# A change to a kernel

A Trainium2 kernel in raw Bass. Each change is traced through the code before it is run; then its result is given, and at the end why.

## The inputs

From the reference program:

~~~python
D_MODEL = 1024
BATCH = 1
SEQ = 512
DEPTH = 1
GRID_W = 64
CTX_LEN = 256
EPS = 1e-6
N_MOD = 6
HG_HEADS = 8
HG_DK = 128
HG_DV = 128
HG_WIDTH = HG_HEADS * HG_DK
HG_CHUNK = 32
CONV_WIDTH = D_MODEL
CONV_K = 3
N_HEADS = 16
N_KV_HEADS = 4
HEAD_DIM = 64
GQA_GROUP = N_HEADS // N_KV_HEADS
ATTN_WIDTH = N_HEADS * HEAD_DIM
KV_WIDTH = N_KV_HEADS * HEAD_DIM
Q_BLOCK = 128
ROPE_THETA = 10000.0
ATTN_SCALE = HEAD_DIM ** -0.5
N_BRANCHES = 3
IN_SPLITS = (HG_WIDTH,) * 5 + (CONV_WIDTH,) * 3 + (ATTN_WIDTH, KV_WIDTH, KV_WIDTH) + (D_MODEL,) * N_BRANCHES
IN_WIDTH = 5 * HG_WIDTH + 3 * CONV_WIDTH + ATTN_WIDTH + 2 * KV_WIDTH + N_BRANCHES * D_MODEL
N_EXPERTS = 16
EXPERT_FF = 1024
CAPACITY_FACTOR = 2
CHUNK = 64
MIX_WIDTH = D_MODEL
POOL_WIDTH = MIX_WIDTH // 2
POOL_WINDOWS = (2, 4, 8, 16)
POOL_GROUPS = len(POOL_WINDOWS)
POOL_GROUP_DIM = POOL_WIDTH // POOL_GROUPS
DN_WIDTH = MIX_WIDTH - POOL_WIDTH
DN_HEADS = 4
DN_HEAD_DIM = DN_WIDTH // DN_HEADS
CONV_K_2 = 4
def setup_inputs(seed=0):
    out = dict(first_inputs(seed))
    for name, value in second_inputs(seed + 1).items():
        if name != "x":
            out[name + "_2"] = value
    return out
def setup_inputs(seed=0):
    import zlib
    import numpy as np
    out = dict(_drawn_inputs(seed))
    spreads = {}
    factors = {'ctx': 6.029,
     'c_ctx': 2.868,
     'hg_norm_g': 4.095,
     'q_norm_g': 8.0,
     'k_norm_g': 8.0,
     'dt_bias_2': 64.0,
     'dn_out_norm_g_2': 4.206,
     'norm_xattn_g_2': 8.0,
     'mem_norm_g_2': 8.0,
     'a_log_2': 8.0,
     'norm_mlp_g_2': 6.505}
    for name, (base, spread) in spreads.items():
        noise = np.random.default_rng([zlib.crc32(name.encode()), seed]).standard_normal(out[name].shape)
        drawn = base * np.exp(spread * noise) if base else spread * noise
        out[name] = jnp.asarray(drawn.astype(out[name].dtype))
    for name, factor in factors.items():
        out[name] = (out[name] * factor).astype(out[name].dtype)
    return out
~~~

## The kernel

This version passes the check below. Parts that the changes do not touch are left out, as marked.

~~~python
from contextlib import ExitStack
import numpy as np
import concourse.bass as bass
from concourse import mybir
F32 = mybir.dt.float32
I32 = mybir.dt.int32
ALU = mybir.AluOpType
ACT = mybir.ActivationFunctionType
AX = mybir.AxisListType.X
P = 128
D = 1024
KC = D // P
S = 512
C = 256
T = C + S
LT, CT_ = S // P, C // P
# ... lines 17 to 21 left out
NE, CAP = 16, 64
# ... lines 23 to 71 left out
CONST_COLS, CONST, CONST_HEAD, CONST_SMALL = layout()
def view(ap, offset, dims):
    return bass.AP(ap.tensor, ap.offset + offset, [tuple(ap.ap[0])] + [tuple(d) for d in dims])
def bcast(ap, n):
    return ap.unsqueeze(len(ap.shape)).to_broadcast(list(ap.shape) + [n])
def bmid(ap, n):
    return view(ap, 0, [(0, n), tuple(ap.ap[-1])])
# ... lines 79 to 84 left out
    def take(self, *dims):
        n = int(np.prod(dims))
        assert self.at + n <= self.hi, (self.at, n, self.hi)
        ap = self.arena[:, self.at:self.at + n]
        self.at += n
        if len(dims) == 2:
            ap = ap.rearrange("p (a b) -> p a b", a=dims[0])
        if len(dims) == 3:
            ap = ap.rearrange("p (a b c) -> p a b c", a=dims[0], b=dims[1])
        return ap
class WeightStream:
# ... lines 96 to 121 left out
    def load(self, eng, name, then=None, between={}):
        ph = self.phases[name]
        n = len(ph["units"])
        for u, (src, dst, _, _) in enumerate(ph["units"]):
# ... lines 126 to 131 left out
        if ph["iters"] > 1:
            with eng.Fori(1, ph["iters"]) as i:
                for u, (src, dst, _, _) in enumerate(ph["units"]):
# ... lines 135 to 140 left out
        pe.wait_ge(self.full[s], i * (16 * per) + (ph["full"][s] + 16 * (ph["slots"][:u].count(s) + 1)))
    def dst(self, name, u):
        return self.phases[name]["units"][u][1]
def mixed_block_kernel(nc, A, out):
    ctx = ExitStack()
    with ctx:
        sems = {}
        def sem(name):
            if name not in sems:
# ... lines 150 to 158 stand in the diff
            return sem(once_at[name][0])
        def await_once(eng, name):
            group, n = once_at[name]
            eng.wait_ge(sem(group), n)
        COLS = 53000
        arena = ctx.enter_context(nc.sbuf_tensor("arena", [P, COLS], F32))
        psum = ctx.enter_context(nc.psum_tensor("psum", [P, 8, BANK], F32))
        fix = Carve(arena, 0, 5230)
# ... lines 167 to 170 left out
        ident, ones, ones_half, rot = (const(n) for n in ("ident", "ones", "ones_half", "rot"))
        cos, sin, eps, slots = (const(n) for n in ("cos", "sin", "eps", "slots"))
# ... lines 173 to 175 left out
        silu_c = fix.take(KC, 2)
        mod = fix.take(48, 2)
        scale1 = fix.take(KC, 2)
        scale2 = fix.take(KC)
# ... lines 180 to 183 left out
        mix_columns = fix.take(2, P)
        N1, N2G, HGN, FIN1, CONV1, ADAB, CVEC, QN, KN, DNN = 0, 8, 16, 24, 32, 56, 104, 120, 121, 122
        MIXN, XN, MEMN, MLPN, FIN2, PSC, CONV2 = 0, 8, 16, 24, 32, 40, 44
        SH_A, SC_A, G_A, SH_F, SC_F, G_F = range(6)
        lo = 5230
        XT = Carve(arena, lo, lo + 4096).take(KC, S)
        lo += 4096
        HT_LO = lo
# ... lines 192 to 202 left out
        RING_LO = COLS - 16384
        UNIT_LO = COLS - 8192
        EXTRA = (lo, RING_LO)
# ... lines 206 to 227 left out
        rows2 = stage.take(P)
# ... lines 229 to 231 left out
        c_exp = stage.take(2 * KC)
# ... lines 233 to 266 left out
        def sp_setup_late(sp):
            assert sp_rows(sp, rows2, ROWS2, sem("rows2_in")) == N_ROWS2
# ... lines 269 to 283 left out
        def pe_setup(pe):
            pe.wait_ge(sem("consts_in"), 16)
            pe.wait_ge(sem("rows1_in"), 16 * N_ROWS1)
            pe.transpose(psum[:, 7, 0:123], rows1[0:123, :], ident[0:123, 0:123]).then_inc(once("rows1_turned"), 1)
# ... lines 288 to 291 left out
            pe.transpose(psum[:, 7, 128:128 + 92], rows2[0:92, :], ident[0:92, 0:92]).then_inc(once("rows_turned"), 1)
# ... lines 293 to 298 left out
        def dve_turn_tile(dve, t):
            at_ = (t * P + C) % T
            dve.wait_ge(sem("turned"), t + 1)
            dve.tensor_copy(HT[:, :, at_:at_ + P], turn_bank(t).rearrange("p (k n) -> p k n", k=KC)).then_inc(sem("turn_out"), 1)
        def dve_setup(dve):
            dve.memset(psum[:, 4:7, :], 0.0)
            dve.drain()
            await_once(dve, "rows1_turned")
# ... lines 307 to 310 left out
            await_once(dve, "c_exp")
# ... lines 312 to 315 left out
            dve.tensor_tensor(silu_c.rearrange("p k w -> p w k"), c_exp.rearrange("p (w k) -> p w k", w=2),
                              vec1[:, CVEC:CVEC + 16].rearrange("p (w k) -> p w k", w=2), ALU.mult)\
               .then_inc(once("silu_c"), 1)
            dve_turn_tile(dve, 1)
            await_once(dve, "rows_turned")
# ... lines 321 to 323 left out
        def act_unit_tile(act, t):
# ... lines 325 to 332 left out
            act.activation(x_unit[:, t, :], token_tile(t), ACT.Identity, scale=root).then_inc(sem("x_unit"), 1)
        def act_setup(act):
# ... lines 335 to 339 left out
            act.activation(c_exp, vec1[:, CVEC:CVEC + 16], ACT.Exp, scale=-1.0).then_inc(once("c_exp"), 1)
# ... lines 341 to 349 left out
        def pe_mod_first(pe, k):
            if k == 0:
                await_once(pe, "silu_c")
# ... lines 353 to 379 left out
        def dve_mod_add(dve, r):
            dve.wait_ge(sem("mod_turned"), r + 1)
            turned = psum[:, 7, :].rearrange("p (c j w) -> p c j w", c=4, j=4)
            bias = vec1[:, ADAB + 16 * r:ADAB + 16 * r + 16].rearrange("p (j c) -> p c j", j=4)
# ... lines 384 to 387 left out
        def dve_mod(dve):
# ... lines 389 to 407 left out
        NORMS = []
        def norm(src, dst, n, scale, shift, bank, work, ready, folded, squares=None, parts=1):
            NORMS.append(dict(src=src, dst=dst, n=n, scale=scale, shift=shift, bank=bank, work=work, ready=ready,
                              folded=folded, squares=dst if squares is None else squares, parts=parts))
            return len(NORMS) - 1
        def sums_until(m):
            return sum(z["parts"] for z in NORMS[:m])
        def folds(m):
            return sum(z["folded"] for j, z in enumerate(NORMS[:m]) if j != n_mix)
# ... lines 417 to 420 left out
        def act_square_chunk(act, m, k):
            z = NORMS[m]
            act.wait_ge(sem(z["ready"](k)[0]), z["ready"](k)[1])
            act.activation(z["squares"][:, k, :], z["src"][:, k, :], ACT.Square).then_inc(sem("squares"), 1)
        def act_root(act, m, bias=None):
            z = NORMS[m]
            r = z["work"][:, 0:z["n"]]
            act.wait_ge(sem("sums"), sums_until(m) + 1)
            act.activation(r, psum[:, z["bank"], 0:z["n"]], ACT.Ln, bias=eps if bias is None else bias, scale=1.0 / D)
            act.drain()
            act.activation(r, r, ACT.Exp, scale=-0.5).then_inc(sem("roots"), 1)
# ... lines 432 to 435 left out
        def dve_fold(dve, m, k):
            z = NORMS[m]
            dve.wait_ge(sem("squares"), KC * m + k + 1)
            dve.tensor_tensor(z["squares"][:, 0, :], z["squares"][:, 0, :], z["squares"][:, k, :], ALU.add)
            dve.drain()
            if k == KC - 2:
                dve.sem_inc(sem("folded"), 1)
        def pe_norm(pe, m):
            z = NORMS[m]
            chunks = (0, KC - 1) if z["folded"] else range(KC)
            if z["folded"]:
                pe.wait_ge(sem("folded"), folds(m) + 1)
            for k in chunks:
                pe.wait_ge(sem("squares"), KC * m + k + 1)
                mm = pe.matmul(psum[:, z["bank"], 0:z["n"]], ones, z["squares"][:, k, :], start=(k == 0), stop=(k == KC - 1))
            mm.then_inc(sem("sums"), 1)
        def dve_norm(dve, m):
            z = NORMS[m]
            r = z["work"][:, 0:z["n"]]
            dve.wait_ge(sem("roots"), sums_until(m) + 1)
            for k in range(KC):
                ins = dve.scalar_tensor_tensor(z["dst"][:, k, :], z["src"][:, k, :], z["scale"](k), r, ALU.mult, ALU.mult)
                if z["shift"] is None:
                    ins.then_inc(sem("normed"), 1)
# ... lines 460 to 463 left out
        def dve_shift(dve, z, k):
            dve.drain()
            dve.tensor_scalar(z["dst"][:, k, :], z["dst"][:, k, :], z["shift"](k), None, ALU.add).then_inc(sem("normed"), 1)
        def normed(eng, m, k):
            eng.wait_ge(sem("normed"), KC * m + k + 1)
        def dve_first(dve):
            for w, at_, end in ((0, C, T), (1, 0, C)):
                for k in range(KC):
                    dve.tensor_scalar(HT[:, k, at_:end], HT[:, k, at_:end], scale1[:, k, w:w + 1],
                                      mod[:, SH_A * KC + k, w:w + 1], ALU.mult, ALU.add).then_inc(sem("first_normed"), 1)
# ... lines 474 to 476 left out
            dve.sem_inc(once("ht_sums"), 1)
# ... lines 478 to 581 left out
        def act_hg_copy(act, i, g):
# ... lines 583 to 585 left out
            if is_first(i) and g == 0:
                act.activation(hq_o[:, 0:S], psum[:, 0, :], ACT.Copy)
                act.activation(hq_o[:, S:2 * S], psum[:, 1, :], ACT.Copy).then_inc(sem("hq_copied"), 1)
# ... lines 589 to 699 left out
        def act_turn_keys(act, i):
            act.wait_ge(sem("keys_turned"), i)
            for b in range(3):
                m = 4 if b < 2 else 2
                ins = act.activation(hw_kt[:, 4 * b:4 * b + m, :],
# ... lines 705 to 749 left out
        def pe_hg(pe):
# ... lines 751 to 813 left out
        def dve_hg(dve):
# ... lines 815 to 943 left out
        def dve_item_done(dve, n):
# ... lines 945 to 967 left out
            if what != "query":
                at_ = C if what == "lat" else 0
# ... lines 970 to 981 left out
        def act_swap(act, n):
            c, what = ITEMS[n]
            m, at_ = item_cols(n), C if what == "lat" else 0
            act.wait_ge(sem("swapped"), n + 1)
            for half in range(2):
                rows = slice(64 * half, 64 * half + 64)
                ins = act.activation(a_k[2 * c + 1 - half][rows, at_:at_ + m], psum[rows, item_bank(n), 0:m], ACT.Copy)
            ins.then_inc(sem("swap_out"), 1)
# ... lines 990 to 1009 left out
        def pe_tail(pe):
# ... lines 1011 to 1057 left out
        def dve_tail(dve):
# ... lines 1059 to 1107 left out
        def turned_copy(eng, s, half):
# ... lines 1109 to 1114 left out
            ins = eng.tensor_copy(dst, src) if half else eng.activation(dst, src, ACT.Copy)
            ins.then_inc(sem(f"turned_out_{half}"), 1)
# ... lines 1117 to 1128 left out
        def act_values(act, q):
            act.wait_ge(sem("weighted"), q + 1)
            act.activation(cT[:, q, :], psum[:, values_place(q), :], ACT.Copy).then_inc(sem("attended"), 1)
# ... lines 1132 to 1152 left out
        def pe_gate(pe, q, phase):
            u = unit_of_fill(q, 0)
            wa, wb = gate_weights(q)
            sums = gate_sums(q)
# ... lines 1157 to 1184 left out
        def act_gate_copy(act, q):
# ... lines 1186 to 1188 left out
            act.activation(gate_a, psum[:, 6, 0:HALF], ACT.Copy).then_inc(sem("gate_copied"), 1)
# ... lines 1190 to 1208 left out
        def act_gate(act, q):
# ... lines 1210 to 1215 left out
            act.activation(m, m, ACT.Exp, scale=-1.0).then_inc(sem("gate_out"), 2)
# ... lines 1217 to 1242 left out
        def pe_attn(pe):
# ... lines 1244 to 1276 left out
        def dve_attn(dve):
# ... lines 1278 to 1352 left out
        def pe_merge(pe):
            pe.wait_ge(sem("branch_out"), FILLED - 1)
            pe_values(pe, PAIRS_Q - 1)
            for n, (kind, c) in enumerate(MERGE):
# ... lines 1357 to 1365 left out
                if n == 2:
                    pe.wait_ge(sem("turn_out"), NT + KC)
                    await_once(pe, "ct_sums")
# ... lines 1369 to 1387 left out
        def act_merge(act):
            act_values(act, PAIRS_Q - 1)
            for n, (kind, c) in enumerate(MERGE):
# ... lines 1391 to 1394 left out
                act.activation(mg_a[n % 2], psum[:, 4 * (n % 2), 0:HALF], ACT.Copy).then_inc(sem("merge_copied"), 1)
                if kind == "g":
                    m = mg_gate[c % 2]
                    act.wait_ge(sem("merge_out"), n + 1)
                    if c >= 2:
                        act.wait_ge(sem("yt_sums"), c - 1)
                    act.activation(m, mg_o[n % 2], ACT.Exp, scale=-1.0)
                    act.drain()
                    act.activation(m, m, ACT.Ln, bias=ones[:, 0:1])
                    act.drain()
                    act.activation(m, m, ACT.Exp, scale=-1.0).then_inc(sem("gate_out"), 1)
                if kind == "o":
                    act_square_chunk(act, n_ffn, 2 * c)
# ... lines 1408 to 1414 stand in the diff
                dve.wait_ge(sem("attended"), 2 * q + 2)
                token_sums(dve, cT[:, 2 * q:2 * q + 2, :], ct_t[:, q])
            dve.sem_inc(once("ct_sums"), 1)
            for n, (kind, c) in enumerate(MERGE):
                o, pair = mg_o[n % 2], slice(2 * c, 2 * c + 2)
                dve.wait_ge(sem("merge_copied"), n + 1)
                if n >= 2 and MERGE[n - 2][0] == "g":
                    dve.wait_ge(sem("gate_out"), FILLED + MERGE[n - 2][1] + 1)
                recombine(dve, 4 * (n % 2), mg_a[n % 2], mg_u, o)
# ... lines 1424 to 1432 left out
                    dve.tensor_tensor(y, y, o.rearrange("p (e n) -> p e n", e=2), ALU.add)
                    dve.drain()
                    token_sums(dve, y, yt_t[:, c])
                    dve.sem_inc(sem("yt_sums"), 1)
                if kind == "o":
                    for e in range(2):
                        dve_stream(dve, 2 * c + e, o[:, e * S:e * S + S])
                    for k in ((), (1,), (2, 3))[c]:
# ... lines 1441 to 1446 stand in the diff
                for k in ((4, 5), (6,))[e]:
                    dve_fold(dve, n_ffn, k)
        def dve_stream(dve, k, branch):
            dve.scalar_tensor_tensor(XT[:, k, :], branch, g_a[:, k:k + 1], stream[:, k, :], ALU.mult, ALU.add)\
               .then_inc(sem("w_out_out"), 1)
        def sp_await_w_out(sp):
            sp.wait_ge(sem("w_out_out"), KC)
        QUADS = [(0, 0), (0, 1), (3, 1), (2, 0), (1, 0), (2, 1), (3, 0)]
        def pe_seven(pe, wa, wb, sums, x, t, base, first, last, ready=None):
            for q in range(KC // 2):
# ... lines 1457 to 1459 left out
                terms = [(wa[:, e, :], x[:, e, 0:HALF]), (wa[:, o, :], x[:, o, 0:HALF]), (wb[:, o, :], t[:, q, 3, :]),
                         (sums[0][:, q, :], t[:, q, 0, :]), (sums[1][:, q, :], t[:, q, 2, :]),
                         (sums[2][:, q, :], t[:, q, 1, :]), (sums[3][:, q, :], x[:, o, HALF:S])]
                for m, (w, v) in enumerate(terms):
                    b, c = QUADS[m]
                    mm = pe.matmul(psum[:, base + b, c * HALF:(c + 1) * HALF], w, v, start=(first and q == 0 and m in (0, 2, 3, 4)),
                                   stop=(last and q == KC // 2 - 1), skip_group_check=True)
            return mm
        def weight_sums(eng, wa, wb, sums, formed):
            a, b = (w.rearrange("p (k h) n -> p h k n", h=2) for w in (wa, wb))
            eng.tensor_tensor(sums[0], b[:, 0], b[:, 1], ALU.add)
            eng.tensor_tensor(sums[2], a[:, 0], b[:, 0], ALU.subtract)
            eng.drain()
            eng.tensor_tensor(sums[1], sums[0], a[:, 0], ALU.subtract)
# ... lines 1474 to 1487 left out
        def recombine(dve, base, a, u, o):
# ... lines 1489 to 1491 left out
            dve.tensor_tensor(u[:, HALF:HALF + S].rearrange("p (j n) -> p j n", j=2),
                              psum[:, base + 2, :].rearrange("p (j n) -> p j n", j=2), bmid(u[:, 0:HALF], 2), ALU.add)
# ... lines 1494 to 1497 left out
        def act_quad(act, g, base, a):
            if g >= 2:
                act.wait_ge(sem("quad_out"), g - 1)
            act.activation(a, psum[:, base, 0:HALF], ACT.Copy).then_inc(sem("quad_copied"), 1)
# ... lines 1502 to 1505 left out
        h2T = Carve(arena, HT_LO, HT_LO + 4096).take(KC, S)
        n_ffn = norm(XT, h2T, S, lambda k: scale2[:, k:k + 1], lambda k: mod[:, SH_F * KC + k, 0:1], 4,
                     Carve(arena, EXTRA[0], EXTRA[1]).take(S), lambda k: ("w_out_out", k + 1), True)
        h2tok = yT.rearrange("p k n -> p (k n)").rearrange("p (t d) -> p t d", t=LT)
        PAIRS = NE // 2
        pairwise = Carve(arena, EXTRA[0], EXTRA[0] + 4096)
        ex = Carve(arena, HT_LO, HT_LO + 6144)
        ys = [pairwise.take(D) for _ in range(2)]
        turned_hot = [pairwise.take(S) for _ in range(2)]
        hot = [pairwise.take(LT, P) for _ in range(2)]
        xs = [ex.take(KC, P) for _ in range(2)]
        whot = [ex.take(LT, P) for _ in range(2)]
        rt = Carve(arena, EXTRA[0] + 4096, RING_LO)
        router = rt.take(KC, NE)
# ... lines 1520 to 1571 stand in the diff
            dve.tensor_tensor(aff, aff, bcast(aff_st[:, :, 0], NE), ALU.subtract)
            dve.drain()
            dve.sem_inc(once("logits_shifted"), 1)
            await_once(dve, "aff_exp")
            dve.tensor_reduce(aff_st[:, :, 0], aff, AX, ALU.add)
            dve.drain()
            dve.reciprocal(aff_st[:, :, 1], aff_st[:, :, 0])
            dve.drain()
            dve.tensor_tensor(aff, aff, bcast(aff_st[:, :, 1], NE), ALU.mult)
            dve.drain()
            dve.sem_inc(once("affinity"), 1)
            await_once(dve, "aff_turned")
            work = [row_work[0:NE, :], row_b[0:NE, :]]
            dve.tensor_copy(work[0], psum[0:NE, 6, :])
            dve.drain()
            for r in range(CAP // 8):
                dve.max(top8[0:NE, r, :], work[r % 2])
                dve.drain()
                dve.match_replace(work[(r + 1) % 2], top8[0:NE, r, :], work[r % 2], -1.0)
                dve.drain()
            chosen = row_b[0:NE, :]
            dve.tensor_scalar(chosen, work[0], 0.0, None, ALU.is_lt)
            dve.drain()
            dve.tensor_tensor_scan(row_work[0:NE, :], chosen, chosen, 0.0, ALU.add, ALU.max)
            dve.drain()
            dve.tensor_tensor(row_work[0:NE, :], row_work[0:NE, :], chosen, ALU.mult)
            dve.drain()
            dve.tensor_scalar(row_a[0:NE, :], row_work[0:NE, :], 1.0, None, ALU.subtract).then_inc(once("slots_row"), 1)
            await_once(dve, "slots_turned")
# ... lines 1601 to 1603 left out
        def dve_hot(dve, i):
# ... lines 1605 to 1607 left out
            for t in range(LT):
                dve.tensor_tensor(hot[i % 2][:, t, :].rearrange("p (e c) -> p e c", e=2), bmid(slots, 2),
                                  bcast(slotT[:, t, 2 * i:2 * i + 2], CAP), ALU.is_equal)
            dve.drain()
            dve.sem_inc(sem("one_hot"), 1)
            for t in range(LT):
                dve.tensor_tensor(whot[i % 2][:, t, :].rearrange("p (e c) -> p e c", e=2),
                                  hot[i % 2][:, t, :].rearrange("p (e c) -> p e c", e=2),
                                  bcast(aff[:, t, 2 * i:2 * i + 2], CAP), ALU.mult)
            dve.drain()
            dve.sem_inc(sem("weighted_hot"), 1)
        def pe_gather(pe, i, half):
            if half == 0:
                pe.wait_ge(sem("one_hot"), i + 1)
            if i == 0:
                pe.wait_ge(sem("htok_out"), 8)
            if i >= 2:
                pe.wait_ge(sem("scatter_out"), KC * (i - 2) + 7 + half)
            for k in range(4):
                for t in range(LT):
                    mm = pe.matmul(psum[:, 6 + half, k * P:(k + 1) * P], h2tok[:, t, (4 * half + k) * P:(4 * half + k + 1) * P],
                                   hot[i % 2][:, t, :], start=(t == 0), stop=(t == LT - 1))
            mm.then_inc(sem("gathered"), 1)
# ... lines 1631 to 1638 stand in the diff
                pe.wait_ge(sem("gather_out"), 2 * (i + 1) + 1)
            else:
                pe.wait_ge(sem("scatter_out"), KC * (i - 1) + 7)
            for t in range(LT):
                mm = pe.transpose(psum[:, 6, t * P:(t + 1) * P], whot[i % 2][:, t, :], ident)
            mm.then_inc(sem("hot_turned"), 1)
        def act_hot_turn(act, i):
            act.wait_ge(sem("hot_turned"), i + 1)
            act.activation(turned_hot[i % 2], psum[:, 6, :], ACT.Copy).then_inc(sem("hot_out"), 1)
        def scatter_bank(i, n):
            return (6, 7, 0, 1, 2, 3, 6, 7)[n] if i == PAIRS - 1 else 6 + n % 2
        def pe_scatter(pe, i, n):
# ... lines 1651 to 1653 left out
            if n == 1 and i < PAIRS - 1:
                pe.wait_ge(sem("gather_out"), 2 * (i + 1) + 2)
# ... lines 1656 to 1688 left out
        def pe_experts(pe):
            pe_gather(pe, 0, 0)
            pe_gather(pe, 0, 1)
            for i in range(PAIRS):
                pe.wait_ge(sem("gather_out"), 2 * i + 2)
# ... lines 1694 to 1731 left out
        def act_experts(act):
            act_gather(act, 0)
            for i in range(PAIRS):
                done(act, "experts", 0, PAIR_UNITS * i + 7)
                act.activation(e_gate, banks(0), ACT.Silu).then_inc(sem("expert_silu"), 1)
                for half in range(2):
                    act.wait_ge(sem("hidden_turned"), 2 * i + half + 1)
                    act.activation(e_hidT[:, 4 * half:4 * half + 4, :], psum[:, half, :].rearrange("p (c t) -> p c t", c=4),
                                   ACT.Copy).then_inc(sem("hidden_out"), 1)
# ... lines 1741 to 1744 left out
                act.activation(ys[i % 2], banks(4), ACT.Copy).then_inc(sem("ys_out"), 1)
        def dve_experts(dve):
# ... lines 1747 to 1763 left out
        after = Carve(arena, HT_LO + 4096, HT_LO + 6144)
        mix_sum = after.take(S)
        FOLDED = KC - 2
        fin_root = X2[:, KC - 1, :]
        fin_weight = vec1[:, FIN1:FIN1 + KC]
        def dve_mix_weights(dve):
# ... lines 1770 to 1777 left out
            dve.sem_inc(once("mix_columns"), 1)
        def dve_mix_fold(dve, k):
            dve.wait_ge(sem("squares"), KC * n_mix + k + 1)
# ... lines 1781 to 1786 left out
            if k == FOLDED - 1:
                dve.sem_inc(once("mix_folded"), 1)
        def pe_mix_norm(pe):
            await_once(pe, "mix_columns")
            await_once(pe, "mix_folded")
            pe.matmul(psum[:, 4, :], ones, mix_sum, start=True, stop=False)
            for n in range(KC - FOLDED):
                k = FOLDED + n
                pe.wait_ge(sem("squares"), KC * n_mix + k + 1)
                mm = pe.matmul(psum[:, 4, :], mix_columns[:, n, :], X2[:, k, :], start=False, stop=(k == KC - 1))
            mm.then_inc(sem("sums"), 1)
# ... lines 1798 to 1801 left out
        def dve_fin_fold(dve):
# ... lines 1803 to 1805 left out
            dve.sem_inc(once("fin_folded"), 1)
        def pe_fin_sum(pe, bank):
            await_once(pe, "fin_folded")
            pe.matmul(psum[:, bank, :], ones, X2[:, 0, :], start=True, stop=True).then_inc(once("fin_sum"), 1)
        def act_fin_root(act, bank):
            await_once(act, "fin_sum")
            act.activation(fin_root, psum[:, bank, :], ACT.Ln, bias=eps, scale=1.0 / D)
            act.drain()
            act.activation(fin_root, fin_root, ACT.Exp, scale=-0.5).then_inc(once("fin_root"), 1)
        def dve_fin_scale(dve):
            await_once(dve, "fin_root")
# ... lines 1817 to 1820 left out
        n_mix = norm(XT, hm, S, lambda k: mix_gain[:, k:k + 1], None, 4, after.take(S),
# ... lines 1822 to 1843 left out
        def sp_small2(sp):
# ... lines 1845 to 1850 left out
            at_, n_ = CONST_COLS["counts"]
            sp.dma_start(counts.rearrange("p a b -> p (a b)"), A["const_table"][:, at_:at_ + n_]).then_inc(sem("pool_in"), 16)
        def product(pe, name, i, u, x, bank, n=S, m=None):
# ... lines 1854 to 1861 left out
        def pe_in2(pe):
# ... lines 1863 to 1867 left out
            mm.then_inc(once("rows2"), 1)
# ... lines 1869 to 1871 left out
            await_once(pe, "fin_root")
            pe_rows_spread(pe)
            await_once(pe, "spread_copied")
            await_once(pe, "columns_copied")
# ... lines 1876 to 1891 left out
        def pe_rows_spread(pe):
            await_once(pe, "row_sums")
# ... lines 1894 to 1896 left out
            mm.then_inc(once("spread"), 1)
# ... lines 1898 to 1901 left out
            mm.then_inc(once("columns"), 1)
        def pe_l2_sum(pe, m):
# ... lines 1904 to 1906 left out
            pe.matmul(psum[:, 6 + m % 2, :], ones, l2_sq[m % 2], start=True, stop=True).then_inc(sem("l2_sum"), 1)
# ... lines 1908 to 1912 left out
        def act_in2(act):
            act.wait_ge(sem("gates_in"), 48)
            await_once(act, "rows2")
# ... lines 1916 to 1918 left out
            act.activation(head_par[GATE, 0:1], head_par[GATE, 0:1], ACT.Exp).then_inc(once("dt_added"), 1)
# ... lines 1920 to 1924 left out
            act.activation(row_e[GATE, :], row_e[GATE, :], ACT.Ln, bias=ones[GATE, 0:1]).then_inc(once("row_ln"), 1)
            act_fin_root(act, 3)
            await_once(act, "spread")
            act.activation(d_gc.rearrange("p (h t) x -> p h (t x)", h=DNH), psum[:, 2:6, :], ACT.Copy).then_inc(once("spread_copied"), 1)
            await_once(act, "d_factors")
# ... lines 1930 to 1932 left out
            await_once(act, "differences")
            act.activation(flat(d_c), flat(d_c), ACT.Abs)
            act.drain()
            act.activation(flat(d_c), flat(d_c), ACT.Exp, scale=-1.0).then_inc(once("decays"), 1)
# ... lines 1937 to 1946 left out
        def act_qkv_copy(act, n):
# ... lines 1948 to 1950 left out
            act.activation(cv_x[n % 2], psum[:, 2 + n % 2, :], ACT.Copy).then_inc(sem("qkv_out"), 1)
# ... lines 1952 to 1956 left out
        def act_l2_root(act, m):
# ... lines 1958 to 1962 left out
            act.activation(l2_rt[m % 2], l2_rt[m % 2], ACT.Exp, scale=-0.5).then_inc(sem("l2_root"), 1)
        def dve_in2(dve):
# ... lines 1965 to 1967 left out
            await_once(dve, "dt_added")
            t, e, g = row_t[GATE, :], row_e[GATE, :], row_g[GATE, :]
            await_once(dve, "row_ln")
# ... lines 1971 to 1976 left out
            dve.sem_inc(once("row_sums"), 1)
            dve_pool(dve, 0)
            dve_fin_scale(dve)
            await_once(dve, "columns")
            for m in range(2):
                ins = dve.tensor_copy(d_cols[:, m].rearrange("p h t -> p t h"),
                                      psum[:, 7 - m, 0:HTN].rearrange("p (t h) -> p t h", t=LT))
            ins.then_inc(once("columns_copied"), 1)
            await_once(dve, "spread_copied")
# ... lines 1986 to 1989 left out
            dve.sem_inc(once("d_factors"), 1)
            dve.tensor_tensor(d_c, d_gc, bcast(gcol, P), ALU.subtract)
            dve.drain()
            dve.sem_inc(once("differences"), 1)
            for gi in range(1, 4):
                dve_pool(dve, gi)
            for n in range(8):
# ... lines 1997 to 1999 left out
                if n == 1:
                    await_once(dve, "decays")
# ... lines 2002 to 2113 left out
            mm.then_inc(sem("both"), 1)
# ... lines 2115 to 2127 left out
        def pe_new_values(pe, t):
            for h in range(DNH):
                m = h * LT + t
                mm = pe.matmul(psum[:, 4 + t % 2, h * P:(h + 1) * P], d_u[:, m, :], d_vb[:, m, :], start=(h == 0), stop=(t == 0),
                               skip_group_check=True)
            return mm
        def pe_dn(pe):
# ... lines 2135 to 2240 left out
                dve.wait_ge(sem("both"), DNH * (l - 1) + h + 1)
# ... lines 2242 to 2259 left out
        def dve_dn(dve):
# ... lines 2261 to 2276 left out
            dve.sem_inc(once("queries_out"), 1)
# ... lines 2278 to 2286 left out
            dve.sem_inc(once("q_decayed"), 1)
# ... lines 2288 to 2320 left out
        def dve_wout2(dve):
# ... lines 2322 to 2334 left out
        def pe_wout2(pe):
# ... lines 2336 to 2338 left out
            for u in range(4):
# ... lines 2340 to 2342 left out
                if u == 1:
                    for h in range(DNH):
                        pe.wait_ge(sem("dn_out"), LT)
                        pe.matmul(psum[:, 4 + h, :], ones, flat(head(d_c, h)), start=True, stop=True).then_inc(sem("dn_mean"), 1)
# ... lines 2347 to 2385 left out
        def pe_mem(pe):
            pe.wait_ge(sem("small_in"), 32)
# ... lines 2388 to 2397 left out
        def pe_xproj(pe):
# ... lines 2399 to 2419 left out
        def act_xproj(act):
            n = 0
            for name, dst in (("xk", lambda u: x_k[:, u, :]), ("xv", lambda u: x_v[:, :, u * P:(u + 1) * P])):
                for u in range(8):
# ... lines 2424 to 2427 left out
                    act.activation(dst(u), src, ACT.Copy).then_inc(sem("xproj_out"), 1)
# ... lines 2429 to 2433 left out
        def dve_norm_x(dve):
            z = NORMS[n_x]
            r = z["work"][:, 0:S]
            dve.wait_ge(sem("roots"), sums_until(n_x) + 1)
            for k in range(KC):
                dve.scalar_tensor_tensor(hx[:, k, :], X2[:, k, :], z["scale"](k), r, ALU.mult, ALU.mult)
# ... lines 2440 to 2443 left out
            dve.sem_inc(sem("normed"), KC)
        def dve_xq(dve):
# ... lines 2446 to 2450 left out
        def pe_xattn(pe):
# ... lines 2452 to 2484 left out
        def act_xattn(act):
            for s in range(18):
# ... lines 2487 to 2492 left out
                if s >= 2:
# ... lines 2494 to 2498 left out
                    act.activation(x_pt[j % 2][:, :, t * P:(t + 1) * P], psum[:, 4 + r % 2, 0:C].rearrange("p (m n) -> p m n", m=CT_),
                                   ACT.Copy).then_inc(sem("turned_out_0"), 1)
# ... lines 2501 to 2503 left out
        def act_xvalues(act, j):
            for c in range(2):
                act.wait_ge(sem("weighted"), PAIRS_Q + 2 * j + c + 1)
                act.activation(xoT[:, 2 * j + c, :], psum[:, 6 + c, :], ACT.Copy).then_inc(sem("attended"), 1)
        def dve_xattn(dve):
# ... lines 2509 to 2528 left out
        def pe_xo(pe):
            for j in XO_JOBS:
                pe_job(pe, j, 4)
        def act_xo(act):
            act.preload_act_table_set("natural_log_exp_and_others")
            for g, j in enumerate(XO_JOBS):
                act_job(act, j)
                act.wait_ge(sem("xo_out"), g + 1)
                for k in (2 * g, 2 * g + 1):
                    act.activation(hx[:, k, :], X2[:, k, :], ACT.Identity, scale=vec2[:, MLPN + k:MLPN + k + 1])\
                       .then_inc(sem("normed"), 1)
                for k in (2 * g, 2 * g + 1):
                    act_square_chunk(act, n_mlp, k)
        def dve_xo(dve):
# ... lines 2543 to 2556 left out
        def pe_mlp_sums(pe, part, base):
            z = NORMS[n_mlp]
            if part == 0:
                pe.wait_ge(sem("folded"), folds(n_mlp) + 1)
                pe.wait_ge(sem("squares"), KC * n_mlp + KC)
# ... lines 2562 to 2564 left out
            mm.then_inc(sem("sums"), 1)
        def act_mlp_root(act, part, base):
            r = work2[:, HALF * part:HALF * part + HALF]
            act.wait_ge(sem("sums"), sums_until(n_mlp) + part + 1)
            act.activation(r, psum[:, base + 1, HALF:S], ACT.Ln, bias=eps, scale=1.0 / D)
            act.drain()
            act.activation(r, r, ACT.Exp, scale=-1.0).then_inc(sem("roots"), 1)
# ... lines 2572 to 2574 left out
        for half in range(2):
            for name, srcs in ((f"up_{half}", [w_up2[16 * half + u] for u in range(16)]),
                               (f"down_{half}", [w_dn2[half, g, b, c] for g in range(4) for b in range(2) for c in range(2)])):
                at_ = [u % 8 for u in range(16)]
# ... lines 2579 to 2595 left out
        for half in range(2):
# ... lines 2597 to 2640 left out
        def pe_mlp(pe):
            for j in range(UP_0, len(JOBS)):
                name, g, b, u = JOBS[j]
                if j in (UP_0 + 3, UP_0 + 4):
                    pe.wait_ge(sem("roots"), sums_until(n_mlp) + j - UP_0 - 2)
# ... lines 2646 to 2662 left out
        def dve_mlp(dve):
            for j in range(UP_0, len(JOBS)):
# ... lines 2665 to 2672 left out
                elif b == 1:
# ... lines 2674 to 2676 left out
                    if j == UP_0 + 9:
                        dve.wait_ge(sem("roots"), sums_until(n_mlp) + 2)
                    dve.tensor_tensor(oo, oo, bmid(work2, 2), ALU.mult)
                    dve.drain()
                    ins = dve.tensor_tensor(xx, xx, oo, ALU.add)
                    if name == "down_1":
                        ins.then_inc(sem("down_out"), 1)
# ... lines 2684 to 2689 left out
        n_last = norm(X2, hx, S, lambda k: vec2[:, FIN2 + k:FIN2 + k + 1], None, 2, work2,
                      lambda k: ("down_out", k // 2 + 1), True)
        out_tok = Carve(arena, CT_LO, CT_LO + 4096).take(LT, D)
        def pe_last(pe):
            for n in range(8):
                if n < 2:
                    normed(pe, n_last, 4 * n + 3)
                if n >= 4:
                    pe.wait_ge(sem(f"last_out_{n % 2}"), (n - 2) // 2)
                for c in range(4):
                    mm = pe.transpose(psum[:, n % 4, c * P:(c + 1) * P], hx[:, 4 * (n % 2) + c, (n // 2) * P:(n // 2 + 1) * P], ident)
                mm.then_inc(sem("last_turned"), 1)
        def last_copy(eng, n):
            eng.wait_ge(sem("last_turned"), n + 1)
            dst, src = out_tok[:, n // 2, (n % 2) * 512:(n % 2) * 512 + 512], psum[:, n % 4, :]
            ins = eng.activation(dst, src, ACT.Copy) if n % 2 else eng.tensor_copy(dst, src)
            ins.then_inc(sem(f"last_out_{n % 2}"), 1)
# ... lines 2707 to 2709 left out
        def dve_last(dve):
            for n in range(0, 8, 2):
                last_copy(dve, n)
        def sp_last(sp):
            for t in range(LT):
                for half in range(2):
                    sp.wait_ge(sem(f"last_out_{half}"), t + 1)
                sp.dma_start(out[0].rearrange("(t p) d -> t p d", p=P)[t], out_tok[:, t, :]).then_inc(sem("stored"), 16)
# ... lines 2718 to 2729 stand in the diff
        block = ctx.enter_context(nc.Block())
        @block.sync
        def _(sp):
            for step in SP_STEPS:
                step(sp)
        @block.tensor
        def _(pe):
            for step in PE_STEPS:
                step(pe)
        @block.vector
        def _(dve):
            for step in DVE_STEPS:
# ... lines 2742 to 2770 left out
~~~

## The check

Each version is built for the chip and then run in the instruction-level simulator with its race detector on. The run must end, and the outputs must be finite and agree with the reference within bounds. A version can fail by a data race, a semaphore race, a deadlock, NaN or inf, wrong values, a read of memory that it has not written, or a refusal by the build. The simulator fills memory that was never written with NaN and refuses most reads of bytes that still belong to an earlier tile.

## Change 1, to the kernel above

~~~diff
--- before.py
+++ after.py
@@ -150,9 +150,9 @@
                 sems[name] = ctx.enter_context(nc.semaphore(name))
             return sems[name]
         ONCE = {
-            "pe_once": ['rows1_turned', 'rows_turned', 'aff_turned', 'slots_turned', 'rows2', 'fin_sum', 'spread', 'columns'],
-            "act_once": ['c_exp', 'logits_out', 'aff_exp', 'dt_added', 'row_ln', 'fin_root', 'spread_copied', 'decays', 'row_exp'],
-            "dve_once": ['silu_c', 'ht_sums', 'ct_sums', 'logits_shifted', 'affinity', 'slots_row', 'mix_columns', 'mix_folded', 'fin_folded', 'row_sums', 'columns_copied', 'd_factors', 'differences', 'queries_out', 'q_decayed'],
+            "pe_once": ['rows1_turned', 'rows_turned', 'router_bias', 'aff_turned', 'slots_turned', 'rows2', 'fin_sum', 'spread', 'columns'],
+            "act_once": ['c_exp', 'aff_exp', 'dt_added', 'row_ln', 'fin_root', 'spread_copied', 'decays', 'row_exp'],
+            "dve_once": ['silu_c', 'ht_sums', 'ct_sums', 'router_scaled', 'logits_out', 'logits_shifted', 'affinity', 'slots_row', 'mix_columns', 'mix_folded', 'fin_folded', 'row_sums', 'columns_copied', 'd_factors', 'differences', 'queries_out', 'q_decayed'],
         }
         once_at = {name: (group, n + 1) for group, names in ONCE.items() for n, name in enumerate(names)}
         def once(name):
@@ -1408,7 +1408,7 @@
                     act_square_chunk(act, n_ffn, 2 * c + 1)
             act_square_chunk(act, n_ffn, KC - 2)
             act_square_chunk(act, n_ffn, KC - 1)
-            act_root(act, n_ffn)
+            act_token_root(act)
         def dve_merge(dve):
             dve_branch(dve, PAIRS_Q - 1, 1)
             for q in range(KC // 2):
@@ -1441,6 +1441,7 @@
                         dve_fold(dve, n_ffn, k)
                 if n == MERGE.index(("o", 1)):
                     dve.memset(psum[:, 5, :], 0.0)
+                    dve_router_weights(dve)
             for e in range(2):
                 done(dve, "w_out", 0, KC - 2 + e)
                 dve_stream(dve, KC - 2 + e, psum[:, 4 + 2 * e, :])
@@ -1520,52 +1521,99 @@
         aff = rt.take(LT, NE)
         aff_st = rt.take(LT, 2)
         slotT = rt.take(LT, NE)
+        router_s = rt.take(KC, NE)
+        router_b = rt.take(KC, NE)
+        bias = rt.take(NE)
+        r_col = rt.take(LT)
         rr = Carve(arena, HT_LO + 4096, HT_LO + 6144)
         aff_row, row_work, row_a, row_b = (rr.take(S) for _ in range(4))
         top8 = rt.take(8, 8)
         def sp_router(sp):
             sp.dma_start(router, A["router_w"][0].rearrange("(k p) e -> p k e", p=P)).then_inc(sem("small_in"), 16)
+        HTOK_ORDER = [0, 2, 1, 3, 4, 5, 6, 7]
+        def dve_router_weights(dve):
+            dve.wait_ge(sem("small_in"), 16)
+            dve.tensor_tensor(router_s, router, bcast(scale2, NE), ALU.mult)
+            dve.tensor_tensor(router_b, router, bcast(mod[:, SH_F * KC:SH_F * KC + KC, 0], NE), ALU.mult)
+            dve.drain()
+            dve.sem_inc(once("router_scaled"), 1)
+        def pe_logits(pe, k):
+            pe.wait_ge(sem("w_out_out"), k + 1)
+            j = 32 * (k % 4)
+            return pe.matmul(psum[j:j + NE, 5, :], router_s[:, k, :], XT[:, k, :], start=(k < 4), stop=(k >= 4))
+        def pe_token_sums(pe):
+            z = NORMS[n_ffn]
+            pe.wait_ge(sem("folded"), folds(n_ffn) + 1)
+            for k in (0, KC - 1):
+                pe.wait_ge(sem("squares"), KC * n_ffn + k + 1)
+                for t in range(LT):
+                    mm = pe.matmul(psum[:, 4, t:t + 1], z["squares"][:, k, t * P:(t + 1) * P], ones[:, 0:1],
+                                   start=(k == 0 and t == 0), stop=(k == KC - 1), skip_group_check=True)
+            mm.then_inc(sem("sums"), 1)
+        def pe_turn_tokens(pe, n):
+            pe.wait_ge(sem("w_out_out"), 6 if n % 2 == 0 else KC)
+            if n >= 4:
+                pe.wait_ge(sem("htok_out"), HTOK_ORDER.index(n - 4) + 1)
+            for c in range(4):
+                mm = pe.transpose(psum[:, n % 4, c * P:(c + 1) * P],
+                                  XT[:, 4 * (n % 2) + c, (n // 2) * P:(n // 2 + 1) * P], ident)
+            mm.then_inc(sem("htok"), 1)
         def pe_router(pe):
-            pe.wait_ge(sem("small_in"), 16)
-            for k in range(KC):
-                normed(pe, n_ffn, k)
-                j = 32 * (k % 4)
-                mm = pe.matmul(psum[j:j + NE, 5, :], router[:, k, :], h2T[:, k, :], start=(k < 4), stop=(k >= 4))
+            await_once(pe, "router_scaled")
+            pe.matmul(psum[:, 7, 0:P], ones, router_b.rearrange("p k e -> p (k e)"), start=True, stop=True)\
+              .then_inc(once("router_bias"), 1)
+            for k in range(KC - 2):
+                pe_logits(pe, k)
+            for n in HTOK_ORDER[0:2]:
+                pe_turn_tokens(pe, n)
+            pe_logits(pe, KC - 2)
+            pe_logits(pe, KC - 1).then_inc(sem("logits"), 1)
+            pe_token_sums(pe)
+            await_once(pe, "logits_out")
+            for t in range(LT):
+                mm = pe.transpose(psum[:, 7, t * P:(t + 1) * P], row_a[:, t * P:(t + 1) * P], ident)
             mm.then_inc(sem("logits"), 1)
-            for n in range(8):
-                if n == 4:
-                    await_once(pe, "logits_out")
-                    for t in range(LT):
-                        mm = pe.transpose(psum[:, 7, t * P:(t + 1) * P], row_a[:, t * P:(t + 1) * P], ident)
-                    mm.then_inc(sem("logits"), 1)
-                if n >= 4:
-                    pe.wait_ge(sem("htok_out"), n - 3)
-                for c in range(4):
-                    mm = pe.transpose(psum[:, n % 4, c * P:(c + 1) * P],
-                                      h2T[:, 4 * (n % 2) + c, (n // 2) * P:(n // 2 + 1) * P], ident)
-                mm.then_inc(sem("htok"), 1)
+            for n in HTOK_ORDER[2:4]:
+                pe_turn_tokens(pe, n)
             await_once(pe, "affinity")
             for t in range(LT):
                 mm = pe.transpose(psum[0:NE, 6, t * P:(t + 1) * P], aff[:, t, :], ident)
             mm.then_inc(once("aff_turned"), 1)
+            for n in HTOK_ORDER[4:]:
+                pe_turn_tokens(pe, n)
             await_once(pe, "slots_row")
             for t in range(LT):
                 mm = pe.transpose(psum[:, 7, t * NE:(t + 1) * NE], row_a[0:NE, t * P:(t + 1) * P], ident[0:NE, 0:NE])
             mm.then_inc(once("slots_turned"), 1)
+        def act_token_root(act):
+            act.wait_ge(sem("sums"), sums_until(n_ffn) + 1)
+            act.activation(r_col, psum[:, 4, 0:LT], ACT.Ln, bias=eps, scale=1.0 / D)
+            act.drain()
+            act.activation(r_col, r_col, ACT.Exp, scale=-0.5).then_inc(sem("roots"), 1)
         def act_router(act):
-            act.wait_ge(sem("logits"), 1)
-            act.activation(row_a, psum[:, 5, :], ACT.Copy).then_inc(once("logits_out"), 1)
-            for n in range(8):
-                act.wait_ge(sem("htok"), n + 1)
-                act.activation(h2tok[:, n // 2, (n % 2) * 512:(n % 2) * 512 + 512], psum[:, n % 4, :], ACT.Copy)\
-                   .then_inc(sem("htok_out"), 1)
-                if n == 4:
-                    await_once(act, "logits_shifted")
-                    act.activation(aff, aff, ACT.Exp).then_inc(once("aff_exp"), 1)
+            await_once(act, "logits_shifted")
+            act.activation(aff, aff, ACT.Exp).then_inc(once("aff_exp"), 1)
+            for at_, n in enumerate(HTOK_ORDER):
+                act.wait_ge(sem("htok"), at_ + 1)
+                act.activation(h2tok[:, n // 2, (n % 2) * 512:(n % 2) * 512 + 512], psum[:, n % 4, :], ACT.Identity,
+                               scale=r_col[:, n // 2:n // 2 + 1]).then_inc(sem("htok_out"), 1)
         def dve_router(dve):
+            dve.sem_inc(sem("normed"), KC)
+            await_once(dve, "router_bias")
+            dve.tensor_reduce(bias, psum[:, 7, 0:P].rearrange("p (k e) -> p e k", e=NE), AX, ALU.add)
+            dve.drain()
+            dve.wait_ge(sem("logits"), 1)
+            dve.tensor_copy(row_a, psum[:, 5, :])
+            dve.drain()
+            dve.sem_inc(once("logits_out"), 1)
             dve.wait_ge(sem("logits"), 2)
             parts = psum[:, 7, :].rearrange("p (t j e) -> p t e j", t=LT, j=4)
             dve.tensor_reduce(aff, parts[:, :, 0:NE, :], AX, ALU.add)
+            dve.drain()
+            dve.wait_ge(sem("roots"), sums_until(n_ffn) + 1)
+            dve.tensor_tensor(aff, aff, bcast(r_col, NE), ALU.mult)
+            dve.drain()
+            dve.tensor_tensor(aff, aff, bmid(bias, LT), ALU.add)
             dve.drain()
             dve.tensor_reduce(aff_st[:, :, 0], aff, AX, ALU.max)
             dve.drain()
@@ -1631,8 +1679,10 @@
         def act_gather(act, i):
             for half in range(2):
                 act.wait_ge(sem("gathered"), 2 * i + half + 1)
-                act.activation(xs[i % 2][:, 4 * half:4 * half + 4, :], psum[:, 6 + half, :].rearrange("p (k n) -> p k n", k=4),
-                               ACT.Copy).then_inc(sem("gather_out"), 1)
+                for k in range(4 * half, 4 * half + 4):
+                    ins = act.activation(xs[i % 2][:, k, :], psum[:, 6 + half, (k % 4) * P:(k % 4 + 1) * P], ACT.Identity,
+                                         scale=scale2[:, k:k + 1], bias=mod[:, SH_F * KC + k, 0:1])
+                ins.then_inc(sem("gather_out"), 1)
         def pe_hot_turn(pe, i):
             pe.wait_ge(sem("weighted_hot"), i + 1)
             if i < PAIRS - 1:
@@ -2718,12 +2768,12 @@
             sp.wait_ge(sem("stored"), 16 * LT)
         def N(f, m):
             return lambda e: f(e, m)
-        PE_STEPS = [pe_setup, pe_hg, pe_tail, pe_attn, pe_merge, N(pe_norm, n_ffn), pe_router, pe_experts, pe_mix_norm, pe_in2, pe_dn, pe_wout2, pe_xproj, pe_xattn, pe_xo, pe_mlp, N(pe_norm, n_last), pe_last]
-        DVE_STEPS = [dve_setup, dve_mod, dve_first, dve_hg, dve_tail, dve_attn, dve_merge, N(dve_norm, n_ffn), dve_router, dve_experts, N(dve_norm, n_mix), dve_in2, dve_dn, dve_wout2, dve_norm_x, dve_xq, dve_xattn, dve_xo, dve_mlp, N(dve_norm, n_last), dve_last]
+        PE_STEPS = [pe_setup, pe_hg, pe_tail, pe_attn, pe_merge, pe_router, pe_experts, pe_mix_norm, pe_in2, pe_dn, pe_wout2, pe_xproj, pe_xattn, pe_xo, pe_mlp, N(pe_norm, n_last), pe_last]
+        DVE_STEPS = [dve_setup, dve_mod, dve_first, dve_hg, dve_tail, dve_attn, dve_merge, dve_router, dve_experts, N(dve_norm, n_mix), dve_in2, dve_dn, dve_wout2, dve_norm_x, dve_xq, dve_xattn, dve_xo, dve_mlp, N(dve_norm, n_last), dve_last]
         ACT_STEPS = [act_setup, act_hg, act_tail, act_attn, act_merge, act_router, act_experts, act_mix_norm, act_in2, act_dn, N(act_norm, n_mem), N(act_squares, n_x), act_xproj, act_xattn, act_xo, act_mlp, act_last_root, act_last]
         BETWEEN = {"mod": {1: sp_setup_late}, "merge": {3: sp_x_again}, "experts": {SLOTS.index(0) - 1: sp_await_w_out}}
         SP_STEPS = [sp_setup] + [lambda e, n=n: ws.load(e, n, sp_mod_late if n == "hg" else None, BETWEEN.get(n, {})) for n in ws.phases]
-        SP_STEPS.insert(6, sp_router)
+        SP_STEPS.insert(5, sp_router)
         SP_STEPS.insert(1 + 1 + 1 + list(ws.phases).index('pool2'), sp_small2)
         SP_STEPS.append(sp_last)
         POOL_STEPS = [pool_hg, pool_merge]
~~~

### Trace

1. The diff, hunk by hunk.
- ONCE: `router_bias` joins pe_once, `logits_out` moves from act_once to dve_once, `router_scaled` joins dve_once.
- act_merge: `act_root` becomes `act_token_root` (bank 4 columns 0 to 3, `r_col`, `sums`, `roots`).
- dve_merge: `dve_router_weights` follows the memset of bank 5.
- Router block: new tiles `router_s`, `router_b`, `bias`, `r_col` (128+128+16+4 columns); logits are taken from XT in bank 5, the bias goes to bank 7, token sums go to bank 4, and tokens turn from XT in banks 0 to 3 in `HTOK_ORDER`.
- act_gather: scale and shift are applied per chunk from banks 6 and 7.
- Step lists: `pe_norm` and `dve_norm` of n_ffn are dropped; `sp_router` moves from index 6 to 5.

2. Do the once counts still match issue order? On PE, `rows1_turned` 1, `rows_turned` 2, `router_bias` 3, `aff_turned` 4, `slots_turned` 5 is the program order. On ACT, `c_exp` 1 and `aff_exp` 2, then the in2 names. On DVE, `ct_sums` 3 precedes the merge loop, `router_scaled` 4 falls inside it, and `logits_out` 5, `logits_shifted` 6, `affinity` 7, `slots_row` 8 follow dve_router. Each group has one incrementing engine. The counts agree.

3. Do the norm counters keep their totals? `sums` gets one increment from pe_token_sums and `roots` one from act_token_root, as n_ffn has parts=1. `normed` lost eight increments with dve_norm; `dve.sem_inc(sem("normed"), KC)` restores them before any later norm. The PE waits `normed(pe, n_ffn, k)` went with the old block, so nothing depends on when those eight arrive. Closed.

4. Is the algebra the same? Old: h = XT·scale2·r + shift. New logits: r·(router·scale2)ᵀXT + Σ router·shift. The ones matmul sums `router_b` over partitions into 128 columns (k e), and the reduce over `"p (k e) -> p e k"` sums k, giving [P,16] equal on all partitions. `bcast(r_col, NE)` is [P,4,16] with token on partition; `bmid(bias, LT)` is [P,4,16] with step 0. The tokens are XTᵀ·r, gathered by a one-hot that selects one token per slot, so adding the shift after the gather adds it once. Chunk k has feature on partition, which fits `scale2[:, k:k+1]` and `mod[:, SH_F * KC + k, 0:1]`. Only rounding differs; a flip of the top 64 needs a near tie.

5. Token sums in bank 4. For k=0, t=0 start=True clears the bank's bits on all four quadrants; t=1,2,3 with start=False meet clear bits and overwrite; k=7 adds in four columns. This is the Trainium skill's PSUM idiom of one `first_mm` and disjoint columns. Is bank 4 still holding w_out chunk 6? pe_logits(7) waited `w_out_out` 8, so `dve_stream` has read it. `squares[:,0]` is complete because `folded` follows fold 6 and a drain, and chunk 7 has its own `squares` wait. Output [128,1] fp32 from two SBUF operands is legal.

6. Bank 5. The memset precedes `router_scaled` with a drain between, and PE awaits that name before pe_logits. k=0..3 start in quadrants 0, 32, 64, 96; k=4..7 accumulate there. Rows 16 to 31 of each quadrant keep zero, so DVE's full copy to `row_a` finds defined data. Each k waits `w_out_out` k+1, and streams are issued in chunk order. The copy awaits `logits` 1, on the last matmul.

7. Bank 7. It was last used by an odd merge trip. MERGE's list is left out, but the old memset of bank 5 at ("o",1) already needs its group of banks 4 to 7 finished, if that trip is odd. Direct w_out products use `4 + 2 * e`, banks 4 and 6 only. The bias matmul awaits `router_scaled`, after that trip's recombine. The logits transposes overwrite bank 7 only after `logits_out`, which follows the bias reduce and a drain on DVE. Slot transposes wait for `slots_row`, after the reduction of `parts`. Closed.

8. Banks 0 to 3. The first transposes, n=0 and 2, wait `w_out_out` 6, and streams 4 and 5 follow the last recombine; that recombine waited `merge_copied`, so ACT's read is finished too. n=1,3 wait 8. For n=4 the wait is `htok_out` 1, n=5 gives 3, n=6 gives 2, n=7 gives 4: each matches the position of the earlier user of that bank. ACT evacuates in the same order with `at_ + 1`.

9. Is there a cycle? PE reaches token sums after folds that DVE does from ACT's squares. ACT's root then runs, and DVE copies the logits. PE transposes them, DVE shifts using `roots`, ACT exponentiates before any `htok` wait, and DVE gives `affinity`. PE turns aff, then n=4..7, which ACT serves freely; `slots_row` does not need them. No cycle there.

10. The new DVE wait on `small_in` 16 inside merge. The DMA now issues after four phases instead of five. If the fourth is merge, SP has merge loads to issue first, and the last of these need slots freed by earlier jobs. The phase list and slot tables are left out, so this cannot be counted. Moving the load forward removes w_out's loads from the chain, the direction that helps.

11. Aliases. `row_a` lies at HT_LO+5120 to 5632, beyond the squares in h2T (4096 columns); DVE writes it after `logits` 1, when PE's merge reads are over. `h2tok` lies over yT and ACT writes it after `logits_shifted`, later still. `xs` and `whot` overlay h2T but come after token sums, through `gathered` on one side and `logits` 2 on the other. `router`, `router_s`, `router_b` sit past EXTRA+4096 and are written during merge. Do mg tiles lie there? Their placement is left out. The old router DMA was also not ordered after merge by any printed wait of its own, so no conflict is shown. The 276 extra columns cannot be totalled against RING_LO.

12. Same-engine operands. ACT reads `r_col` as scale after writing it; the Trainium skill's VectorE page warns that such an operand can be stale without a semaphore, for a ScalarE scale as well. Here ACT awaits `logits_shifted`, which DVE raises after waiting `roots`, so the Exp has completed. Ln to Exp has a drain. DVE's chain on `aff` has a drain between each dependent pair, as does `bias`, before its late use. `scale2` and `mod` date from the modulation steps, and ACT has waited on later DVE counts.

13. act_gather. Four activations per half, and the fourth carries the single increment; ACT is strict FIFO per the Trainium skill, so `gather_out` keeps its total of two per pair. PSUM input with [P,1] SBUF scale and bias is legal on ScalarE.

14. Weighing. No printed line gives a fault. The riskiest new access is `r_col` as ACT's scale, closed by `await_once(act, "logits_shifted")`. What remains is unseen: tile placement in EXTRA during merge, and the phase order behind the earlier router load. The forecast is a pass, with a race over an unseen alias as the main alternative.

Verdict before the run: it passes the check (chance of passing: 75 in 100).

### Result

The version passed the check. It also gave the right result on a Trainium2 chip.

## Why change 1 passed

A near version failed with a data race:

~~~text
PsumBankConflict: PSUM bank conflict (core 0): PE WRITE(psum) and the earlier Activation READ(psum) both use PSUM bank 1, partitions 0-31, and nothing orders them: the earlier instruction is Activation instruction #394 and engine PE is only synchronized with Activation instructions through #393.
Prior Instruction I-12733 : ACT Activation wait:S[htok]>=3 out=[dt.float32@arena_set+28270:[[53000, 128], [1, 512]]] in=[dt.float32@psum_set+512:[[4096, 128], [1, 512]], 0, dt.float32@arena_set+36486:[[53000, 128], [1, 1]], 0] func=ActivationFunctionType.Identity  update:S[htok_out]++1
[cut]
~~~

From that version to this one:

~~~diff
--- before.py
+++ after.py
@@ -1554,5 +1554,5 @@
             pe.wait_ge(sem("w_out_out"), 6 if n % 2 == 0 else KC)
             if n >= 4:
-                pe.wait_ge(sem("htok_out"), n - 3)
+                pe.wait_ge(sem("htok_out"), HTOK_ORDER.index(n - 4) + 1)
             for c in range(4):
                 mm = pe.transpose(psum[:, n % 4, c * P:(c + 1) * P],
~~~

The easiest thing to break was the reuse of banks 0 to 3 under the new order `HTOK_ORDER = [0, 2, 1, 3, 4, 5, 6, 7]`. ACT evacuates in that order, so tile n=1 is its third copy, not its second. PE's transposes for n=5 go to bank 1 (`n % 4`), where n=1 stood, and must wait for three copies. `HTOK_ORDER.index(n - 4) + 1` gives 1, 3, 2, 4 for n=4, 5, 6, 7, exactly the position of each bank's previous tile.

The near version waited `n - 3`: 1, 2, 3, 4. Only n=5 is too low. Its message shows this: the ACT instruction waits `S[htok]>=3`, reads `psum_set+512` (bank 1) and is #394, while PE is synchronized only through #393, the second copy. PE's own instruction is not printed; n=5 is likely, being the transpose tile that writes bank 1 with a wait of 2.

No other PE wait covers it: `affinity` reaches ACT only through `aff_exp`, issued before the first copy. The rule is the Trainium skill's PSUM page: two engines on one bank and quadrant must be ordered by a semaphore.

The trace in hindsight. Step 8 decided it: it computed "`htok_out` 1, n=5 gives 3, n=6 gives 2, n=7 gives 4", each the right position, and the near run confirms that 2 is too few for n=5. Step 14 named `r_col` as the riskiest access; the near version failed in the bank reuse instead. Steps 7, 10 and 11 rested on left-out lines: the MERGE list, the phase order, and tile placement in EXTRA. So did step 8's claim that streams 4 and 5 follow the last recombine. The pass settles these for the simulator, and the separate chip run gave the right result.

To carry over. When a change reorders the tiles that rotate through PSUM banks, recompute each reuse wait from the previous tile's position in the evacuation order, not from its tile number.
